# A change to a kernel

A Trainium2 kernel in Tile. Each change is traced through the code before it is run; then its result is given, and at the end why.

## The inputs

From the reference program:

~~~python
D_MODEL = 2048
BATCH = 1
SEQ = 1024
DEPTH = 2
D_MIX = D_MODEL
EPS = 1e-6
SWA_HEAD_DIM = 64
SWA_HEADS = D_MIX // 2 // SWA_HEAD_DIM
SWA_KV_HEADS = 4
SWA_GROUP = SWA_HEADS // SWA_KV_HEADS
SWA_WIDTH = SWA_HEADS * SWA_HEAD_DIM
SWA_KV_WIDTH = SWA_KV_HEADS * SWA_HEAD_DIM
WINDOW = 128
ROT_DIM = SWA_HEAD_DIM // 4
ROPE_THETA = 500000.0
SG_WIDTH = D_MIX // 4
SG_GROUPS = 8
SG_GROUP_DIM = SG_WIDTH // SG_GROUPS
SG_CHUNK = 128
GLA_HEADS = 4
GLA_WIDTH = D_MIX // 4
GLA_DV = GLA_WIDTH // GLA_HEADS
GLA_DK = GLA_DV // 2
GLA_KEY_WIDTH = GLA_HEADS * GLA_DK
GLA_GATE_RANK = 16
GLA_GATE_TAU = 16.0
GLA_CHUNK = 64
IN_SIZES = (SWA_WIDTH, SWA_KV_WIDTH, SWA_KV_WIDTH,
            SG_WIDTH, SG_WIDTH,
            GLA_KEY_WIDTH, GLA_KEY_WIDTH, GLA_WIDTH,
            GLA_GATE_RANK,
            D_MIX)
IN_PROJ_WIDTH = SWA_WIDTH + 2 * SWA_KV_WIDTH + 2 * SG_WIDTH + 2 * GLA_KEY_WIDTH + GLA_WIDTH + GLA_GATE_RANK + D_MIX
_drawn_inputs = setup_inputs
def setup_inputs(seed: int = 0) -> dict:
    key = jax.random.key(seed)
    ks = jax.random.split(key, 17)
    nrm = jax.random.normal
    f32 = jnp.float32
    x = nrm(ks[0], (BATCH, SEQ, D_MODEL), f32)
    c = nrm(ks[1], (BATCH, D_MODEL), f32)
    positions = jax.random.randint(ks[2], (BATCH, 1), 0, 4096, dtype=jnp.int32) + jnp.arange(SEQ, dtype=jnp.int32)[None, :]
    w_mod = nrm(ks[3], (DEPTH, D_MODEL, 3 * D_MODEL), f32) * (0.5 * D_MODEL ** -0.5)
    b_mod = 0.01 * nrm(ks[4], (DEPTH, 3 * D_MODEL), f32)
    g_pre = 1.0 + 0.05 * nrm(ks[5], (DEPTH, D_MODEL), f32)
    g_post = 1.0 + 0.05 * nrm(ks[6], (DEPTH, D_MODEL), f32)
    w_in = nrm(ks[7], (DEPTH, D_MODEL, IN_PROJ_WIDTH), f32) * (D_MODEL ** -0.5)
    w_out = nrm(ks[8], (DEPTH, D_MIX, D_MODEL), f32) * (D_MIX ** -0.5)
    swa_sinks = 0.5 * nrm(ks[9], (DEPTH, SWA_HEADS), f32)
    sg_w = nrm(ks[10], (DEPTH, SG_GROUPS, SG_CHUNK, SG_CHUNK), f32) * (SG_CHUNK ** -0.5)
    sg_b = 1.0 + 0.1 * nrm(ks[11], (DEPTH, SG_GROUPS, SG_CHUNK), f32)
    sg_ln_g = 1.0 + 0.05 * nrm(ks[12], (DEPTH, SG_WIDTH), f32)
    sg_ln_b = 0.02 * nrm(ks[13], (DEPTH, SG_WIDTH), f32)
    gla_w_gate_up = nrm(ks[14], (DEPTH, GLA_GATE_RANK, GLA_KEY_WIDTH), f32) * (GLA_GATE_RANK ** -0.5)
    gla_b_gate = 0.1 * nrm(ks[15], (DEPTH, GLA_KEY_WIDTH), f32)
    gla_norm_g = 1.0 + 0.05 * nrm(ks[16], (DEPTH, GLA_DV), f32)
    return {'x': x, 'c': c, 'positions': positions, 'w_mod': w_mod, 'b_mod': b_mod,
            'g_pre': g_pre, 'g_post': g_post, 'w_in': w_in, 'w_out': w_out, 'swa_sinks': swa_sinks,
            'sg_w': sg_w, 'sg_b': sg_b, 'sg_ln_g': sg_ln_g, 'sg_ln_b': sg_ln_b,
            'gla_w_gate_up': gla_w_gate_up, 'gla_b_gate': gla_b_gate, 'gla_norm_g': gla_norm_g}
def setup_inputs(seed=0):
    import zlib
    import numpy as np
    out = dict(_drawn_inputs(seed))
    spreads = {}
    factors = {'b_mod': 3.028,
     'g_post': 2.672,
     'swa_sinks': 8.0,
     'sg_b': 2.753,
     'sg_ln_g': 7.894,
     'sg_ln_b': 33.546,
     'gla_b_gate': 3.668,
     'gla_norm_g': 3.72}
    for name, (base, spread) in spreads.items():
        noise = np.random.default_rng([zlib.crc32(name.encode()), seed]).standard_normal(out[name].shape)
        drawn = base * np.exp(spread * noise) if base else spread * noise
        out[name] = __import__('jax').numpy.asarray(drawn.astype(out[name].dtype))
    for name, factor in factors.items():
        out[name] = (out[name] * factor).astype(out[name].dtype)
    return out
~~~

## The kernel

This version passes the check below. Parts that the changes do not touch are left out, as marked.

~~~python
from contextlib import ExitStack, contextmanager
import concourse.bass as bass
import concourse.tile as tile
from concourse import mybir
from concourse.masks import make_identity
from concourse._compat import with_exitstack
F32 = mybir.dt.float32
F32R = mybir.dt.float32r
I32 = mybir.dt.int32
U8 = mybir.dt.uint8
AF = mybir.ActivationFunctionType
ALU = mybir.AluOpType
AX = mybir.AxisListType
PSUM = bass.MemoryType.PSUM
DRAM = bass.MemoryType.DRAM
P = 128
D = 2048
SEQ = 1024
DEPTH = 2
NH = 2
H = SEQ // NH
NT = H // P
NK = D // P
KC = 2
EPS = 1e-6
GROUPS = ("kcq", "q0", "q1", "sv", "su", "zb", "cv", "zc", "za0", "za1")
GELU_C = 0.7978845608028654
CAP = -640.0
PRIO = 2000
@with_exitstack
def hybrid_kernel(ctx: ExitStack, tc: tile.TileContext, a, y_out):
    nc = tc.nc
    const = ctx.enter_context(tc.tile_pool(name="const", bufs=1))
    dram = ctx.enter_context(tc.tile_pool(name="dram", bufs=1, space=DRAM))
# ... lines 35 to 52 stand in the diff
    def urgent():
        return tc.high_priority(offset=PRIO)
    @contextmanager
    def later(d):
        tc.cur_priority = tc.cur_priority + d
# ... lines 58 to 64 stand in the diff
        return mx.tile([P, 512], F32, tag="mx", name="mx")
    def pjt():
        return pj.tile([P, 512], F32, tag="pj", name="pj")
    def col(n, name):
        return sm.tile([P, n], F32, tag=name, name=name)
    ident = const.tile([P, P], F32, name="ident")
    make_identity(nc, ident)
    ones = const.tile([P, P], F32, name="ones")
    V.memset(ones, 1.0)
    neg = const.tile([P, P], F32, name="neg")
    V.memset(neg, -1e30)
    amask = const.tile([P, 2, P], F32, name="amask")
    load(amask, a["k_amask"])
    pmask = const.tile([P, P], U8, name="pmask")
    pm32 = t2((P, P), I32)
    load(pm32, a["k_pmask"])
    V.tensor_copy(pmask, pm32)
    gmask = const.tile([P, 4, P], U8, name="gmask")
    gm32 = t2((P, 4, P), I32)
    load(gm32, a["k_gmask"])
# ... lines 85 to 90 stand in the diff
    def rsqrt(out, src, n):
        i = sm.tile([P, n], I32, tag="rq_i", name="rq_i")
        V.tensor_scalar(i, src.bitcast(I32), 1, None, ALU.logical_shift_right)
        V.tensor_scalar(i, i, -1.0, 1597463007.0, ALU.mult, ALU.add)
        yv = i.bitcast(F32)
        for it in range(4):
            w = sm.tile([P, n], F32, tag="rq_w", name="rq_w")
            V.tensor_tensor(w, yv, yv, ALU.mult)
            V.scalar_tensor_tensor(w, w, -0.5, src, ALU.mult, ALU.mult)
            dst = out if it == 3 else sm.tile([P, n], F32, tag="rq_y", name="rq_y")
            V.scalar_tensor_tensor(dst, w, 1.5, yv, ALU.add, ALU.mult)
            yv = dst
    craw = const.tile([P, NK], F32, name="craw")
    load(craw, a["c"])
    sc = const.tile([P, NK], F32, name="sc")
    S.activation(sc, craw, AF.Tanh, scale=0.5)
# ... lines 107 to 130 stand in the diff
                if k == 0:
                    V.tensor_scalar(r, r, two_pi / 4, None, ALU.add)
                V.tensor_scalar(r, r, 3.1415925, -3.1415925, ALU.min, ALU.max)
                S.activation(r, r, AF.Sin)
                if k == 1:
                    V.tensor_scalar(r, r, fcol[:, 1:2], None, ALU.mult)
                load(cs_d[h][k], r)
    acol = [const.tile([P, NK], F32, name=f"acol{l}") for l in range(DEPTH)]
    bcol = [const.tile([P, NK], F32, name=f"bcol{l}") for l in range(DEPTH)]
    mb = [const.tile([P, 2, NK], F32, name=f"mb{l}") for l in range(DEPTH)]
    gpc = [const.tile([P, NK], F32, name=f"gpc{l}") for l in range(DEPTH)]
    gate_d = [[dram.tile([P, 512], F32, name=f"gate{l}_{n}") for n in range(4)] for l in range(DEPTH)]
# ... lines 143 to 178 stand in the diff
        load(bm, a["b_mod"][l:l + 1, 2 * D + n * 512:2 * D + (n + 1) * 512].broadcast_to([P, 512]))
        gp = t2()
        load(gp, a["g_post"][l:l + 1, n * 512:(n + 1) * 512].broadcast_to([P, 512]))
        V.tensor_tensor(bm, ps, bm, ALU.add)
        V.tensor_tensor(bm, bm, gp, ALU.mult)
# ... lines 184 to 199 stand in the diff
        tot = col(NT, "xtot")
        V.tensor_reduce(tot, ss, AX.X, ALU.add)
        V.tensor_scalar(tot, tot, 1.0 / D, EPS, ALU.mult, ALU.add)
        r = const.tile([P, NT], F32, name=f"rstd{l}_{h}")
        rsqrt(r, tot, NT)
        rstd[l, h] = r
    def split(v):
        s = act_p.tile([P, 2, 512], F32R, tag="act", name="act")
# ... lines 208 to 216 stand in the diff
            PE.transpose(pt[:, t * P:(t + 1) * P], xt[:, t], ident)
        v = t2()
        V.tensor_scalar(v, pt, acol[l][:, j:j + 1], bcol[l][:, j:j + 1], ALU.mult, ALU.add)
        return split(v)
    def pieces(src, cols):
        for kc in range(NK // KC):
            raw = wraw_p.tile([P, KC, cols], F32, tag="wraw", name="wraw")
            hl = whl_p.tile([P, 2, KC, cols], F32R, tag="whl", name="whl")
            with urgent():
                load(raw, src[:, kc * KC:(kc + 1) * KC])
                S.copy(hl[:, 0], raw)
                V.tensor_tensor(hl[:, 1], raw, hl[:, 0].bitcast(F32), ALU.subtract)
            for k in range(KC):
                yield kc * KC + k, hl[:, 0, k], hl[:, 1, k]
    def proj_f(src, cols, slots):
        nm = cols // P
        ps = [pjt() for _ in range(nm)]
        for k, whi, wlo in pieces(src, cols):
            xhi, xlo = slots[k][:, 0], slots[k][:, 1]
            for m in range(nm):
                c = slice(m * P, (m + 1) * P)
                PE.matmul(ps[m], lhsT=whi[:, c], rhs=xhi, start=(k == 0), stop=False)
                PE.matmul(ps[m], lhsT=whi[:, c], rhs=xlo, start=False, stop=False)
                PE.matmul(ps[m], lhsT=wlo[:, c], rhs=xhi, start=False, stop=(k == NK - 1))
        return ps
    def proj_t(src, cols, slots):
        ps = [pjt() for _ in range(NT)]
        for k, whi, wlo in pieces(src, cols):
            for t in range(NT):
                c = slice(t * P, (t + 1) * P)
                xhi, xlo = slots[k][:, 0, c], slots[k][:, 1, c]
                o = ps[t][:, :cols]
                PE.matmul(o, lhsT=xhi, rhs=whi, start=(k == 0), stop=False)
                PE.matmul(o, lhsT=xhi, rhs=wlo, start=False, stop=False)
# ... lines 251 to 261 stand in the diff
        V.tensor_tensor(dst, dst, sh, ALU.add)
    def silu2(dst, ps):
        t = t2()
        S.activation(t, ps, AF.Tanh, scale=0.5)
        V.scalar_tensor_tensor(dst, t, 1.0, ps, ALU.add, ALU.mult)
    def gelu2(dst, ps):
        x = t2()
        u = t2()
        with urgent():
            S.copy(x, ps)
        S.activation(u, x, AF.Square)
        V.tensor_scalar(u, u, 0.044715, 1.0, ALU.mult, ALU.add)
        V.tensor_tensor(u, u, x, ALU.mult)
        S.activation(u, u, AF.Tanh, scale=GELU_C)
        V.scalar_tensor_tensor(dst, u, 1.0, x, ALU.add, ALU.mult)
    y_d = [[dram.tile([P, 512], F32, name=f"y{h}_{j}") for j in range(NK)] for h in range(NH)]
    state = {}
    kprev = {}
    vprev = {}
# ... lines 281 to 284 left out
    for l in range(DEPTH):
        s_ = const.tile([P, 16], F32, name=f"nsink{l}")
        load(s_, a["swa_sinks"][l:l + 1].broadcast_to([P, 16]))
        V.tensor_scalar(s_, s_, -1.0, None, ALU.mult)
        nsink.append(s_)
        b_ = const.tile([P, 2], F32, name=f"bgate{l}")
        load(b_, a["gla_b_gate"][l])
        bgate.append(b_)
        w_ = const.tile([16, 256], F32, name=f"wup{l}")
        load(w_, a["gla_w_gate_up"][l])
        wup.append(w_)
        b2_ = const.tile([P, 8], F32, name=f"sgb{l}")
        load(b2_, a["sg_b"][l])
# ... lines 298 to 304 stand in the diff
                sp = mxt().rearrange("p (b k) -> p b k", b=2)
                for b in range(2):
                    n = 2 * bp + b
                    PE.matmul(sp[:, b], lhsT=q[rows, n * P:(n + 1) * P], rhs=kf[j][rows, n * P:n * P + 256],
                              start=True, stop=True)
                first = h == 0 and bp == 0
                if first:
                    G.tensor_copy(M[:, p, 0], neg)
                    S.copy(M[:, p, 1], sp[:, 1, 0:P])
                else:
                    S.copy(M[:, p, 2 * bp:2 * bp + 2], sp[:, :, 0:P])
                V.copy_predicated(M[:, p, 2 * bp:2 * bp + 2], pmask.unsqueeze(1).broadcast_to([P, 2, P]),
                                  sp[:, :, P:2 * P])
        Mf = M.rearrange("p a b k -> p (a b) k")
        mxv = col(8, "at_mx")
        V.tensor_reduce(mxv, Mf, AX.X, ALU.max)
        nm = col(8, "at_nm")
        ns = nsink[l][:, 2 * i:2 * i + 2].unsqueeze(2).broadcast_to([P, 2, NT])
        V.scalar_tensor_tensor(nm.rearrange("p (a b) -> p a b", a=2), mxv.rearrange("p (a b) -> p a b", a=2),
                               -0.125, ns, ALU.mult, ALU.min)
        es = col(8, "at_es")
        V.tensor_tensor(es.rearrange("p (a b) -> p a b", a=2), nm.rearrange("p (a b) -> p a b", a=2), ns, ALU.subtract)
        S.activation(es, es, AF.Exp)
        den = col(8, "at_den")
        for k in range(8):
            S.activation(Mf[:, k], Mf[:, k], AF.Exp, bias=nm[:, k:k + 1], scale=0.125, accum_out=den[:, k:k + 1])
        V.tensor_tensor(den, den, es, ALU.add)
        V.reciprocal(den, den)
        V.tensor_tensor(Mf, Mf, den.unsqueeze(2).broadcast_to([P, 8, P]), ALU.mult)
        pts = []
        for p in range(2):
# ... lines 336 to 342 stand in the diff
        yp = mxt()
        for n in range(NT):
            prev = not (h == 0 and n == 0)
            for w in range(2 if prev else 1):
                for p in range(2):
                    g = 2 * j + p
                    vv = vt[n + 1 - w]
                    PE.matmul(yp[64 * p:64 * p + 64, n * P:(n + 1) * P], lhsT=vv[:, g * 64:g * 64 + 64],
                              rhs=pts[p][:, w, n], start=(w == 0), stop=(w == 1 or not prev))
        yt = t2()
        S.activation(yt, yp, AF.Copy, scale=0.5)
        load(y_d[h][i], yt)
    def tok_to_y(h, ytok, base):
        for c in range(4):
            tp = mxt()
            for n in range(NT):
                PE.transpose(tp[:, n * P:(n + 1) * P], ytok[n][:, c * P:(c + 1) * P], ident)
# ... lines 360 to 371 stand in the diff
        for i in range(2):
            ps = mxt()
            PE.matmul(ps, lhsT=wup[l][:, i * P:(i + 1) * P], rhs=cgT, start=True, stop=True)
            mn = t2()
            V.tensor_scalar(mn, ps, bgate[l][:, i:i + 1], 0.0, ALU.add, ALU.min)
            ab = t2()
            S.activation(ab, ps, AF.Abs, bias=bgate[l][:, i:i + 1])
            S.activation(ab, ab, AF.Exp, scale=-1.0)
            S.activation(ab, ab, AF.Ln, bias=1.0)
            V.scalar_tensor_tensor(mn, mn, CAP, ab, ALU.max, ALU.subtract)
            b = hold()
            V.tensor_tensor_scan(b, rmask, mn, 0.0, ALU.mult, ALU.add)
            bs.append(b)
        return bs
    def gla_scores(l, h, i, cq, ck, b):
        sts = []
        for p in range(2):
            st = hold((P, NT, P))
            G.memset(st, 0.0)
            sts.append(st)
        def level(hs):
            nb = 512 // (2 * hs)
            x = hold()
            bv = b.rearrange("p (n s) -> p n s", s=2 * hs)
            xv = x.rearrange("p (n s) -> p n s", s=2 * hs)
            V.tensor_tensor(xv, bv, bv[:, :, hs - 1:hs].broadcast_to([P, nb, 2 * hs]), ALU.subtract)
            S.activation(x, x, AF.Abs)
            S.activation(x, x, AF.Exp, scale=-1.0 / 16)
            kv = ck.rearrange("p (n s) -> p n s", s=2 * hs)
            qv = cq.rearrange("p (n s) -> p n s", s=2 * hs)
# ... lines 402 to 431 left out
        kk = hold()
        S.activation(kk, dq, AF.Exp, scale=-1.0 / 16)
        S.activation(dq, dq, AF.Exp, scale=1.0 / 16)
# ... lines 435 to 444 left out
        S.activation(qd, b, AF.Exp, scale=1.0 / 16)
# ... lines 446 to 451 left out
        S.activation(kd, kd, AF.Exp, scale=-1.0 / 16)
        V.tensor_tensor(kd, kd, ck, ALU.mult)
        tp = mxt()
# ... lines 455 to 459 left out
    def gla_blocks(l, h, res, cv):
        outs = []
        for n in range(NT):
            op = [mxt() for _ in range(2)]
            c = slice(n * P, (n + 1) * P)
            first = h == 0 and n == 0
            for i in range(2):
                for p in range(2):
                    hd = 2 * i + p
                    r = slice(64 * p, 64 * p + 64)
                    sts, qd, el, kt = res[i]
                    oc = op[p][:, i * P:(i + 1) * P]
                    if not first:
                        PE.matmul(oc, lhsT=qd[r, c], rhs=state[l][r, i], start=True, stop=False)
                    PE.matmul(oc, lhsT=sts[p][:, n], rhs=cv[n][:, hd * P:(hd + 1) * P], start=first, stop=True)
            if not (h == NH - 1 and n == NT - 1):
                sp = mxt()
                for i in range(2):
                    for p in range(2):
                        hd = 2 * i + p
                        PE.matmul(sp[64 * p:64 * p + 64, i * P:(i + 1) * P], lhsT=res[i][3][:, n, 64 * p:64 * p + 64],
                                  rhs=cv[n][:, hd * P:(hd + 1) * P], start=True, stop=True)
                st = sm.tile([P, 2, P], F32, tag="gstate", name="gstate")
                if first:
                    V.tensor_copy(st.rearrange("p a b -> p (a b)"), sp[:, 0:2 * P])
                else:
                    for i in range(2):
                        V.scalar_tensor_tensor(st[:, i], state[l][:, i], res[i][2][:, n:n + 1], sp[:, i * P:(i + 1) * P],
                                               ALU.mult, ALU.add)
                state[l] = st
            ob = hold((P, 4, P))
            for p in range(2):
                S.copy(ob.rearrange("p (i q) d -> p i q d", q=2)[:, :, p], op[p][:, 0:2 * P].rearrange("p (i d) -> p i d", i=2))
            outs.append(ob)
        ss = sm.tile([P, NT, 4], F32, tag="gss", name="gss")
        for n in range(NT):
            for hd in range(4):
                junk = t2((P, P))
                S.activation(junk, outs[n][:, hd], AF.Square, accum_out=ss[:, n, hd:hd + 1])
        ssf = ss.rearrange("p n h -> p (n h)")
        V.tensor_scalar(ssf, ssf, 1.0 / P, EPS, ALU.mult, ALU.add)
        rs = sm.tile([P, NT, 4], F32, tag="grs", name="grs")
        rsqrt(rs.rearrange("p n h -> p (n h)"), ssf, 16)
        for n in range(NT):
            V.tensor_tensor(outs[n], outs[n], rs[:, n].unsqueeze(2).broadcast_to([P, 4, P]), ALU.mult)
        return outs
    def in_phase(l, h, slots, between):
        W = a["w_in"]
# ... lines 508 to 553 stand in the diff
        for n in range(NT):
            gelu2(vn[n], ps[n])
            st = col(6, "ln_st")
            V.bn_stats(st, vn[n])
            V.bn_aggr(mv[:, n], st)
        var = col(NT, "ln_var")
        V.tensor_scalar(var.unsqueeze(2), mv[:, :, 1:2], 4.0 * EPS, None, ALU.add)
        rs = col(NT, "ln_rs")
        rsqrt(rs, var, NT)
        lng = hold()
        load(lng, a["sg_ln_g"][l:l + 1].broadcast_to([P, 512]))
        lnb = hold()
        load(lnb, a["sg_ln_b"][l:l + 1].broadcast_to([P, 512]))
        for n in range(NT):
            V.tensor_scalar(vn[n], vn[n], mv[:, n, 0:1], rs[:, n:n + 1], ALU.subtract, ALU.mult)
            V.tensor_tensor(vn[n], vn[n], lng, ALU.mult)
            V.tensor_tensor(vn[n], vn[n], lnb, ALU.add)
        between("sv")
        ps = proj_t(gi["su"], 512, slots)
        uz = []
        for n in range(NT):
            t = hold()
            gelu2(t, ps[n])
            uz.append(t)
        between("su")
# ... lines 579 to 585 stand in the diff
            t = hold((P, 4, P))
            load(t, a["sg_w"][l, :, 4 * k:4 * k + 4])
            G.affine_select(t, t, pattern=[[0, 4], [1, P]], compare_op=ALU.is_ge, fill=0.0, base=0, channel_multiplier=-1)
            sgw.append(t)
        for n in range(NT):
            ps_ = mxt()
            for g in range(8):
                PE.matmul(ps_[:, g * 64:(g + 1) * 64], lhsT=sgw[g // 4][:, g % 4], rhs=vn[n][:, g * 64:(g + 1) * 64],
                          start=True, stop=True)
            pv = ps_.rearrange("p (g c) -> p g c", c=64)
            V.tensor_tensor(vn[n].rearrange("p (g c) -> p g c", c=64), pv,
                            sgb[l].unsqueeze(2).broadcast_to([P, 8, 64]), ALU.add)
# ... lines 598 to 632 stand in the diff
                for m in range(4):
                    i = 4 * g + m
                    s = hold()
                    silu2(s, ps[m])
                    yt = t2()
                    load(yt, y_d[h][i])
                    V.tensor_tensor(s, s, yt, ALU.mult)
                    ys[i] = split(s)
        ps = proj_f(gi["za0"], 512, slots)
        ya(0)
        ps = proj_f(gi["za1"], 512, slots)
        with urgent():
            for i in range(8, 16):
                yt = t2()
                load(yt, y_d[h][i])
                ys[i] = split(yt)
        ya(1)
        between("za1")
        return [ys[i] for i in (0, 1, 2, 3, 8, 9, 10, 11, 12, 13, 14, 15, 4, 5, 6, 7)]
    def out_phase(l, h, ys, between):
# ... lines 653 to 659 stand in the diff
                for t in range(NT):
                    junk = t2()
                    S.activation(junk, ps[t], AF.Square, accum_out=ss[:, t, n:n + 1])
                    o = hold()
                    V.tensor_tensor(o, ps[t], gt, ALU.mult)
                    og[t, n] = o
            if n == 2:
                between()
        tot = col(NT, "xtot")
        V.tensor_reduce(tot, ss, AX.X, ALU.add)
        V.tensor_scalar(tot, tot, 1.0 / D, EPS, ALU.mult, ALU.add)
        ro = col(NT, "ro")
        rsqrt(ro, tot, NT)
        sx = sm.tile([P, NT, 4], F32, tag="xss4", name="xss4")
# ... lines 674 to 681 stand in the diff
                    r0 = h * H + t * P
# ... lines 683 to 716 stand in the diff
            if k + 1 < len(phases):
                l2, h2 = phases[k + 1]
                with urgent():
                    for j in range(NK):
# ... lines 721 to 729 stand in the diff
    heads = []
    for t in range(8):
        j, r = divmod(t, 4)
        heads += [(2 * j) * 4 + r, (2 * j + 1) * 4 + r]
    qc = np.concatenate([np.arange(h * 64, h * 64 + 64) for h in heads])
    w = i["w_in"]
    def ktiles(cols):
        m = w[:, :, cols]
        return m.reshape(L, 16, P, -1).transpose(0, 2, 1, 3)
    r = np.arange
    cols = {
        "kcq": np.concatenate([r(1024, 1280), r(2560, 2816)]),
        "q0": qc[:512], "q1": qc[512:],
        "sv": r(2048, 2560), "su": r(1536, 2048), "zb": r(4624, 5136),
        "cv": r(3072, 3584), "zc": r(5136, 5648),
# ... lines 745 to 747 left out
    o["w_in"] = np.stack([ktiles(cols[g]) for g in GROUPS], axis=1)
    o["w_vcg"] = ktiles(np.concatenate([r(1280, 1536), r(3584, 3600)]))
    o["w_ck"] = ktiles(r(2816, 3072))
    rows = np.concatenate([qc[:512], r(1024, 2048), qc[512:]])
    o["w_out"] = i["w_out"][:, rows].reshape(L, 16, P, 4, 512).transpose(0, 3, 2, 1, 4)
# ... lines 753 to 761 stand in the diff
    o["g_post"] = i["g_post"]
    o["swa_sinks"] = i["swa_sinks"][:, heads]
    o["sg_w"] = i["sg_w"].transpose(0, 3, 1, 2)
    o["sg_b"] = i["sg_b"].transpose(0, 2, 1)
    o["sg_ln_g"] = i["sg_ln_g"]
    o["sg_ln_b"] = i["sg_ln_b"]
    o["gla_w_gate_up"] = i["gla_w_gate_up"]
    o["gla_b_gate"] = i["gla_b_gate"].reshape(L, 2, P).transpose(0, 2, 1)
    o["gla_norm_g"] = i["gla_norm_g"]
    k, q = np.meshgrid(r(P), r(P), indexing="ij")
    o["k_amask"] = np.stack([k <= q, k > q], axis=1).astype(np.float32)
    o["k_pmask"] = (q <= k).astype(np.int32)
    def lev(hs):
# ... lines 775 to 780 stand in the diff
    o["k_fcol"] = np.stack([freq, sign], axis=1).astype(np.float32)
    return o
def kernel(**inputs):
    import numpy as _np
    import concourse.bacc as _bacc
# ... lines 786 to 791 left out
    for name in _INS:
        a = _np.ascontiguousarray(laid[name])
        arrays[f"in_{name}_dram"] = a
        args[name] = nc.dram_tensor(f"in_{name}_dram", a.shape, _mybir.dt.from_np(a.dtype), kind="ExternalInput").ap()
    out = nc.dram_tensor("out_0_dram", (1, SEQ, D), _mybir.dt.float32, kind="ExternalOutput").ap()
# ... lines 797 to 800 left out
~~~

## The check

Each version is built for the chip and then run in the instruction-level simulator with its race detector on. The run must end, and the outputs must be finite and agree with the reference within bounds. A version can fail by a data race, a semaphore race, a deadlock, NaN or inf, wrong values, a read of memory that it has not written, or a refusal by the build. The simulator fills memory that was never written with NaN and refuses most reads of bytes that still belong to an earlier tile. Tile gives a tile its slot at its first write; tiles of one tag take their slots in the order in which the code first writes them, while other ready work may be reordered; a deadlock over slots is found when the kernel is built.

## Change 1, to the kernel above

~~~diff
--- before.py
+++ after.py
@@ -35,18 +35,11 @@
     act_p = ctx.enter_context(tc.tile_pool(name="act", bufs=17))
     wraw_p = ctx.enter_context(tc.tile_pool(name="wraw", bufs=3))
     whl_p = ctx.enter_context(tc.tile_pool(name="whl", bufs=3))
-    hold_p = ctx.enter_context(tc.tile_pool(name="hold", bufs=18))
-    t2_p = ctx.enter_context(tc.tile_pool(name="t2", bufs=7))
-    gp_p = ctx.enter_context(tc.tile_pool(name="gp", bufs=2))
-    cs_p = ctx.enter_context(tc.tile_pool(name="cs", bufs=1))
-    kf_p = ctx.enter_context(tc.tile_pool(name="kf", bufs=3))
-    v_p = ctx.enter_context(tc.tile_pool(name="v", bufs=6))
-    m_p = ctx.enter_context(tc.tile_pool(name="m", bufs=1))
-    pt_p = ctx.enter_context(tc.tile_pool(name="pt", bufs=2))
-    wm_p = ctx.enter_context(tc.tile_pool(name="wm", bufs=3))
+    t2_p = ctx.enter_context(tc.tile_pool(name="t2", bufs=6))
     sm = ctx.enter_context(tc.tile_pool(name="sm", bufs=2))
-    pj = ctx.enter_context(tc.tile_pool(name="pj", bufs=5, space=PSUM))
-    mx = ctx.enter_context(tc.tile_pool(name="mx", bufs=3, space=PSUM))
+    pj = ctx.enter_context(tc.tile_pool(name="pj", bufs=6, space=PSUM))
+    mx = ctx.enter_context(tc.tile_pool(name="mx", bufs=2, space=PSUM))
+    pools = {}
     V, S, G, PE = nc.vector, nc.scalar, nc.gpsimd, nc.tensor
     def load(out, in_):
         nc.sync.dma_start(out=out, in_=in_)
@@ -58,7 +51,7 @@
         yield
         tc.cur_priority = max(tc.cur_priority - d, 0)
     def hold(shape=(P, 512), dt=F32):
-        return hold_p.tile(list(shape), dt, tag="hold", name="hold")
+        return pools["hold"].tile(list(shape), dt, tag="hold", name="hold")
     def t2(shape=(P, 512), dt=F32):
         return t2_p.tile(list(shape), dt, tag="t2", name="t2")
     def mxt():
@@ -85,6 +78,8 @@
     V.tensor_copy(gmask, gm32)
     fcol = const.tile([P, 2], F32, name="fcol")
     load(fcol, a["k_fcol"])
+    sel = const.tile([P, 1], F32, name="sel")
+    load(sel, a["k_sel"])
     rmask = const.tile([P, 512], F32, name="rmask")
     V.memset(rmask, 1.0)
     V.memset(rmask.rearrange("p (b t) -> p b t", t=P)[:, :, 0:1], 0.0)
@@ -107,24 +102,24 @@
     V.scalar_tensor_tensor(sc, sc, 1.0, craw, ALU.add, ALU.mult)
     V.tensor_scalar(sc, sc, 0.5, None, ALU.mult)
     cs_d = [[dram.tile([P, H], F32, name=f"cs{h}_{k}") for k in range(2)] for h in range(NH)]
-    def rope_tables():
+    def rope_tables(pool):
         two_pi = 6.283185307179586
         c1 = 6.28125
         c2 = 0.00193500518798828125
         c3 = two_pi - c1 - c2
         magic = 12582912.0
         for h in range(NH):
-            pi_ = t2((P, H), I32)
+            pi_ = pool.tile([P, H], I32, name="rt_pi")
             load(pi_, a["positions"][0:1, h * H:(h + 1) * H].broadcast_to([P, H]))
-            ang = t2((P, H))
+            ang = pool.tile([P, H], F32, name="rt_ang")
             V.tensor_copy(ang, pi_)
             V.tensor_scalar(ang, ang, fcol[:, 0:1], None, ALU.mult)
             for k in range(2):
-                n = t2((P, H))
+                n = pool.tile([P, H], F32, name="rt_n")
                 V.tensor_scalar(n, ang, 1.0 / two_pi, 0.25 if k == 0 else 0.0, ALU.mult, ALU.add)
                 V.tensor_scalar(n, n, magic, None, ALU.add)
                 V.tensor_scalar(n, n, magic, None, ALU.subtract)
-                r = t2((P, H))
+                r = pool.tile([P, H], F32, name="rt_r")
                 V.scalar_tensor_tensor(r, n, -c1, ang, ALU.mult, ALU.add)
                 V.scalar_tensor_tensor(r, n, -c2, r, ALU.mult, ALU.add)
                 V.scalar_tensor_tensor(r, n, -c3, r, ALU.mult, ALU.add)
@@ -143,36 +138,43 @@
     for l in range(DEPTH):
         load(mb[l], a["b_mod_col"][l])
         load(gpc[l], a["g_pre"][l])
-    def mod_step(l, j):
-        accs = None
+    def mod_columns(l, c, acc, vec):
+        ps = mxt()
+        for s in range(4):
+            PE.matmul(ps[:, s:s + 1], lhsT=acc[:, s * P:(s + 1) * P], rhs=vec, start=True, stop=True)
+        for k in range(2):
+            j = 2 * c + k
+            V.tensor_tensor(bcol[l][:, j:j + 1], ps[:, 2 * k:2 * k + 1], mb[l][:, 0, j:j + 1], ALU.add)
+            t = col(1, "mod_t")
+            V.tensor_tensor(t, ps[:, 2 * k + 1:2 * k + 2], mb[l][:, 1, j:j + 1], ALU.add)
+            V.scalar_tensor_tensor(acol[l][:, j:j + 1], t, 1.0, gpc[l][:, j:j + 1], ALU.add, ALU.mult)
+    def mod_pe(l, c, pool, scb):
+        ps = mxt()
         for q in range(8):
-            w = wm_p.tile([P, 2, 2, P], F32, tag="wm", name="wm")
-            load(w, a["w_mod_s"][l, j, :, 2 * q:2 * q + 2])
+            w = pool.tile([P, 2, 512], F32, name="wm0", bufs=7)
+            load(w, a["w_mod"][l, c, :, 2 * q:2 * q + 2])
             for kk in range(2):
                 k = 2 * q + kk
-                wv = w[:, kk].rearrange("p s c -> p (s c)")
-                if accs is None:
-                    accs = t2((P, 2 * P))
-                    V.tensor_scalar(accs, wv, sc[:, k:k + 1], None, ALU.mult)
-                else:
-                    V.scalar_tensor_tensor(accs, wv, sc[:, k:k + 1], accs, ALU.mult, ALU.add)
-        ps = mxt()
-        for s in range(2):
-            PE.matmul(ps[:, s:s + 1], lhsT=accs[:, s * P:(s + 1) * P], rhs=ones[:, 0:1], start=True, stop=True)
-        V.tensor_tensor(bcol[l][:, j:j + 1], ps[:, 0:1], mb[l][:, 0, j:j + 1], ALU.add)
-        t = col(1, "mod_t")
-        V.tensor_tensor(t, ps[:, 1:2], mb[l][:, 1, j:j + 1], ALU.add)
-        V.scalar_tensor_tensor(acol[l][:, j:j + 1], t, 1.0, gpc[l][:, j:j + 1], ALU.add, ALU.mult)
-    def mod_gate(l, n):
-        acc = None
-        for q in range(16):
-            w = wm_p.tile([P, 512], F32, tag="wm", name="wm")
-            load(w, a["w_mod_g"][l, n, :, q])
-            if acc is None:
-                acc = t2()
-                V.tensor_scalar(acc, w, sc[:, q:q + 1], None, ALU.mult)
+                r = 32 * (k % 4)
+                PE.matmul(ps[r:r + 32, :], lhsT=scb[:, k], rhs=w[:, kk], start=(k < 4), stop=(k >= 12))
+        acc = pool.tile([P, 512], F32, name="mod_acc", bufs=2)
+        S.copy(acc, ps)
+        mod_columns(l, c, acc, sel)
+    def mod_start(l, c):
+        acc = pools["ma"].tile([P, 512], F32, tag="ma", name="ma")
+        for k in range(NK):
+            w = pools["wm"].tile([P, 512], F32, tag="wm", name="wm")
+            load(w, a["w_mod"][l, c, :, k])
+            if k == 0:
+                V.tensor_scalar(acc, w, sc[:, k:k + 1], None, ALU.mult)
             else:
-                V.scalar_tensor_tensor(acc, w, sc[:, q:q + 1], acc, ALU.mult, ALU.add)
+                V.scalar_tensor_tensor(acc, w, sc[:, k:k + 1], acc, ALU.mult, ALU.add)
+        return l, c, acc
+    def mod_finish(l, c, acc):
+        if c < 8:
+            mod_columns(l, c, acc, ones[:, 0:1])
+            return
+        n = c - 8
         ps = mxt()
         PE.matmul(ps, lhsT=ones, rhs=acc, start=True, stop=True)
         bm = t2()
@@ -184,16 +186,19 @@
         load(gate_d[l][n], bm)
     rstd = {}
     xsrc = {}
-    x1_d = [[dram.tile([P, NT, P], F32, name=f"x1_{h}_{j}") for j in range(NK)] for h in range(NH)]
+    x1_d = [[dram.tile([4, P, NT, P], F32, name=f"x1_{h}_{n}") for n in range(4)] for h in range(NH)]
     def x_tile(l, h, j):
-        return a["x"][h, j] if l == 0 else x1_d[h][j]
-    def x_stats(h):
-        ss = sm.tile([P, NT, NK], F32, tag="xss", name="xss")
+        return a["x"][h, j] if l == 0 else x1_d[h][j // 4][j % 4]
+    def x_row(l, h, n, t):
+        src = a["x"][h, 4 * n:4 * n + 4] if l == 0 else x1_d[h][n]
+        return src[:, :, t].rearrange("j p c -> p j c")
+    def x_stats(h, tile_of):
+        ss = sm.tile([P, NT, NK], F32, tag="xss", name="xss", bufs=1)
         for j in range(NK):
-            xt = t2((P, NT, P))
+            xt = tile_of()
             load(xt, x_tile(0, h, j))
             for t in range(NT):
-                junk = t2((P, P))
+                junk = sm.tile([P, P], F32, tag="junk", name="junk")
                 S.activation(junk, xt[:, t], AF.Square, accum_out=ss[:, t, j:j + 1])
         finish_stats(0, h, ss)
     def finish_stats(l, h, ss):
@@ -208,9 +213,10 @@
         S.copy(s[:, 0], v)
         V.tensor_tensor(s[:, 1], v, s[:, 0].bitcast(F32), ALU.subtract)
         return s
-    def h_fill(l, h, j):
-        xt = t2((P, NT, P))
-        load(xt, x_tile(l, h, j))
+    def h_fill(l, h, j, xt=None):
+        if xt is None:
+            xt = t2((P, NT, P))
+            load(xt, x_tile(l, h, j))
         V.tensor_tensor(xt, xt, rstd[l, h].unsqueeze(2).broadcast_to([P, NT, P]), ALU.mult)
         pt = mxt()
         for t in range(NT):
@@ -251,11 +257,8 @@
                 PE.matmul(o, lhsT=xlo, rhs=whi, start=False, stop=(k == NK - 1))
         return ps
     swap = [i + 8 if i < 8 else i - 8 if i < 16 else i for i in range(32)]
-    def rope(dst, ps, cst):
-        raw = t2()
+    def rope(dst, raw, cst):
         sh = t2()
-        with urgent():
-            S.copy(raw, ps)
         V.stream_shuffle(sh, raw, swap)
         V.tensor_tensor(dst, raw, cst[0], ALU.mult)
         V.tensor_tensor(sh, sh, cst[1], ALU.mult)
@@ -298,7 +301,7 @@
         sgb.append(b2_)
     def attention(l, h, i, q, kf, vt):
         j = i // 4
-        M = m_p.tile([P, 2, NT, P], F32, tag="M", name="M")
+        M = pools["m"].tile([P, 2, NT, P], F32, tag="M", name="M")
         for bp in range(2):
             for p in range(2):
                 rows = slice(64 * p, 64 * p + 64)
@@ -336,7 +339,7 @@
             tp = mxt()
             for n in range(NT):
                 PE.transpose(tp[:, n * P:(n + 1) * P], M[:, p, n], ident)
-            pt = pt_p.tile([P, 2, NT, P], F32, tag="PT", name="PT")
+            pt = pools["pt"].tile([P, 2, NT, P], F32, tag="PT", name="PT")
             V.tensor_tensor(pt, tp.rearrange("p (n q) -> p n q", n=NT).unsqueeze(1).broadcast_to([P, 2, NT, P]),
                             amask.unsqueeze(2).broadcast_to([P, 2, NT, P]), ALU.mult)
             pts.append(pt)
@@ -360,12 +363,10 @@
             yt = t2()
             S.copy(yt, tp)
             load(y_d[h][base + c], yt)
-    def gates(l, cg_ps, cgT_unused=None):
+    def gates(l, cg):
         tp = mxt()
         for n in range(NT):
-            cg = col(16, "cg")
-            S.copy(cg, cg_ps[n])
-            PE.transpose(tp[0:16, n * P:(n + 1) * P], cg, ident)
+            PE.transpose(tp[0:16, n * P:(n + 1) * P], cg[n], ident)
         cgT = t2((16, 512))
         S.copy(cgT, tp[0:16, :])
         bs = []
@@ -508,46 +509,64 @@
         gi = {n: W[l, k] for k, n in enumerate(GROUPS)}
         cst = []
         for k in range(2):
-            t = cs_p.tile([P, H], F32, tag=f"cs{k}", name=f"cs{k}")
+            t = pools["cs"].tile([P, H], F32, tag=f"cs{k}", name=f"cs{k}")
             load(t, cs_d[h][k])
             cst.append(t)
+        def evac(n, tile_of, ps, scale=1.0):
+            out = []
+            with urgent():
+                for m in range(n):
+                    t = tile_of()
+                    if scale == 1.0:
+                        S.copy(t, ps[m])
+                    else:
+                        S.activation(t, ps[m], AF.Copy, scale=scale)
+                    out.append(t)
+            return out
         ps = proj_f(gi["kcq"], 512, slots)
-        kf = []
+        kf = [pools["kf"].tile([P, P + H], F32, tag="kf", name="kf") for _ in range(2)]
+        kraw = evac(2, t2, ps)
+        cq = evac(2, hold, ps[2:], 0.125)
         for j in range(2):
-            k_ = kf_p.tile([P, P + H], F32, tag="kf", name="kf")
             if h == 0:
-                V.memset(k_[:, 0:P], 0.0)
+                V.memset(kf[j][:, 0:P], 0.0)
             else:
-                V.tensor_copy(k_[:, 0:P], kprev[l][j][:, H:H + P])
-            rope(k_[:, P:], ps[j], cst)
-            kf.append(k_)
+                V.tensor_copy(kf[j][:, 0:P], kprev[l][j][:, H:H + P])
+            rope(kf[j][:, P:], kraw[j], cst)
         kprev[l] = kf
-        cq = []
-        for i in range(2):
-            t = hold()
-            with urgent():
-                S.activation(t, ps[2 + i], AF.Copy, scale=0.125)
-            cq.append(t)
+        ck = evac(2, hold, proj_f(a["w_ck"][l], 256, slots))
         between("kcq")
         ps = proj_t(a["w_vcg"][l], 272, slots)
-        vt = [vprev.get(l)]
-        cgs = []
-        for n in range(NT):
-            t = v_p.tile([P, 256], F32, tag="v", name="v")
+        vt = evac(4, lambda: pools["v"].tile([P, 272], F32, tag="v", name="v"), [p_[:, 0:272] for p_ in ps])
+        vt = [vprev.get(l)] + vt
+        vprev[l] = vt[-1]
+        b = gates(l, [t[:, 256:272] for t in vt[1:]])
+        res = [gla_scores(l, h, i, cq[i], ck[i], b[i]) for i in range(2)]
+        between("vcg")
+        def q_group(g):
+            ps = proj_f(gi[f"q{g}"], 512, slots)
+            qs = evac(4, lambda: pools["q"].tile([P, 512], F32, tag="q", name="q"), ps)
+            for m in range(4):
+                rope(qs[m], qs[m], cst)
+                attention(l, h, 4 * g + m, qs[m], kf, vt)
+            between(f"q{g}")
+        q_group(0)
+        cv = evac(4, hold, proj_t(gi["cv"], 512, slots))
+        outs = gla_blocks(l, h, res, cv)
+        between("cv")
+        q_group(1)
+        ps = proj_t(gi["zc"], 512, slots)
+        gn = hold()
+        load(gn.rearrange("p (h d) -> p h d", h=4), a["gla_norm_g"][l:l + 1].unsqueeze(1).broadcast_to([P, 4, P]))
+        for n in range(NT):
+            t = t2()
             with urgent():
-                S.copy(t, ps[n][:, 0:256])
-            vt.append(t)
-            cgs.append(ps[n][:, 256:272])
-        vprev[l] = vt[-1]
-        b = gates(l, cgs)
-        between("vcg")
-        for g in range(2):
-            ps = proj_f(gi[f"q{g}"], 512, slots)
-            for m in range(4):
-                q = t2()
-                rope(q, ps[m], cst)
-                attention(l, h, 4 * g + m, q, kf, vt)
-            between(f"q{g}")
+                silu2(t, ps[n])
+            V.scalar_tensor_tensor(t, t, 0.5, gn, ALU.mult, ALU.mult)
+            of = outs[n].rearrange("p h d -> p (h d)")
+            V.tensor_tensor(of, of, t, ALU.mult)
+        tok_to_y(h, [o.rearrange("p h d -> p (h d)") for o in outs], 12)
+        between("zc")
         ps = proj_t(gi["sv"], 512, slots)
         vn = [hold() for _ in range(NT)]
         mv = sm.tile([P, NT, 2], F32, tag="ln_mv", name="ln_mv")
@@ -579,7 +598,8 @@
         ps = proj_t(gi["zb"], 512, slots)
         for n in range(NT):
             t = t2()
-            silu2(t, ps[n])
+            with urgent():
+                silu2(t, ps[n])
             V.scalar_tensor_tensor(uz[n], uz[n], 0.25, t, ALU.mult, ALU.mult)
         sgw = []
         for k in range(2):
@@ -598,35 +618,6 @@
             V.tensor_tensor(vn[n], vn[n], uz[n], ALU.mult)
         tok_to_y(h, vn, 8)
         between("zb")
-        ps = proj_f(a["w_ck"][l], 256, slots)
-        ck = []
-        for i in range(2):
-            t = hold()
-            with urgent():
-                S.copy(t, ps[i])
-            ck.append(t)
-        res = [gla_scores(l, h, i, cq[i], ck[i], b[i]) for i in range(2)]
-        between("ck")
-        ps = proj_t(gi["cv"], 512, slots)
-        cv = []
-        for n in range(NT):
-            t = hold()
-            with urgent():
-                S.copy(t, ps[n])
-            cv.append(t)
-        outs = gla_blocks(l, h, res, cv)
-        between("cv")
-        ps = proj_t(gi["zc"], 512, slots)
-        gn = hold()
-        load(gn.rearrange("p (h d) -> p h d", h=4), a["gla_norm_g"][l:l + 1].unsqueeze(1).broadcast_to([P, 4, P]))
-        for n in range(NT):
-            t = t2()
-            silu2(t, ps[n])
-            V.scalar_tensor_tensor(t, t, 0.5, gn, ALU.mult, ALU.mult)
-            of = outs[n].rearrange("p h d -> p (h d)")
-            V.tensor_tensor(of, of, t, ALU.mult)
-        tok_to_y(h, [o.rearrange("p h d -> p (h d)") for o in outs], 12)
-        between("zc")
         ys = {}
         def ya(g):
             with urgent():
@@ -653,7 +644,7 @@
         og = {}
         ss = sm.tile([P, NT, 4], F32, tag="oss", name="oss")
         for n in range(4):
-            gt = gp_p.tile([P, 512], F32, tag="gp", name="gp")
+            gt = pools["gp"].tile([P, 512], F32, tag="gp", name="gp")
             load(gt, gate_d[l][n])
             ps = proj_t(a["w_out"][l, n], 512, ys)
             with urgent():
@@ -674,8 +665,7 @@
         for n in range(4):
             for t in range(NT):
                 xr = t2()
-                for c in range(4):
-                    load(xr[:, c * P:(c + 1) * P], x_tile(l, h, 4 * n + c)[:, t])
+                load(xr.rearrange("p (j c) -> p j c", j=4), x_row(l, h, n, t))
                 o = og[t, n]
                 V.scalar_tensor_tensor(o, o, ro[:, t:t + 1], xr, ALU.mult, ALU.add)
                 if l == DEPTH - 1:
@@ -683,34 +673,35 @@
                     load(y_out[0, r0:r0 + P, n * 512:(n + 1) * 512], o)
                 else:
                     S.activation(xr, o, AF.Square, accum_out=sx[:, t, n:n + 1])
-                    for c in range(4):
-                        load(x1_d[h][4 * n + c][:, t], o[:, c * P:(c + 1) * P])
+                    load(x_row(l + 1, h, n, t), o.rearrange("p (j c) -> p j c", j=4))
         if l < DEPTH - 1:
             finish_stats(l + 1, h, sx)
-    x_stats(0)
     slots = []
-    for j in range(NK):
-        mod_step(0, j)
-        slots.append(h_fill(0, 0, j))
-    with later(300):
-        rope_tables()
+    with tc.tile_pool(name="start", bufs=1) as st:
+        xts = [st.tile([P, NT, P], F32, name=f"x0_{j}") for j in range(NK)]
+        scb = st.tile([P, NK, 32], F32, name="scb")
+        V.tensor_copy(scb, sc.unsqueeze(2).broadcast_to([P, NK, 32]))
+        it = iter(xts)
+        x_stats(0, lambda: next(it))
+        rope_tables(st)
+        for c in range(8):
+            mod_pe(0, c, st, scb)
+            for j in (2 * c, 2 * c + 1):
+                slots.append(h_fill(0, 0, j, xts[j]))
+    for name, bufs in (("hold", 18), ("gp", 2), ("cs", 1), ("kf", 3), ("v", 6), ("q", 4), ("m", 1), ("pt", 2), ("wm", 3),
+                       ("ma", 2)):
+        pools[name] = ctx.enter_context(tc.tile_pool(name=name, bufs=bufs))
+    todo = [(0, 8 + n) for n in range(4)] + [(1, c) for c in range(12)]
+    doing = []
     phases = [(l, h) for l in range(DEPTH) for h in range(NH)]
     for k, (l, h) in enumerate(phases):
         def between(name, l=l, h=h):
-            if (l, h) == (0, 0):
-                if name == "kcq":
-                    with later(1000):
-                        for n in range(4):
-                            mod_gate(0, n)
-                if name == "q0":
-                    with later(1000):
-                        x_stats(1)
-            if (l, h) == (0, 1) and name == "kcq":
-                with later(3000):
-                    for j in range(NK):
-                        mod_step(1, j)
-                    for n in range(4):
-                        mod_gate(1, n)
+            while doing:
+                mod_finish(*doing.pop(0))
+            if todo:
+                doing.append(mod_start(*todo.pop(0)))
+            if (l, h) == (0, 0) and name == "zb":
+                x_stats(1, lambda: pools["wm"].tile([P, NT, P], F32, tag="wm", name="wm"))
         ys = in_phase(l, h, slots, between)
         nxt = []
         def fill(k=k):
@@ -721,9 +712,9 @@
                         nxt.append(h_fill(l2, h2, j))
         out_phase(l, h, ys, fill)
         slots = nxt
-_INS = ["x", "c", "positions", "w_mod_s", "w_mod_g", "b_mod", "b_mod_col", "g_pre", "g_post", "w_in", "w_vcg", "w_ck",
+_INS = ["x", "c", "positions", "w_mod", "b_mod", "b_mod_col", "g_pre", "g_post", "w_in", "w_vcg", "w_ck",
         "w_out", "swa_sinks", "sg_w", "sg_b", "sg_ln_g", "sg_ln_b", "gla_w_gate_up", "gla_b_gate", "gla_norm_g",
-        "k_amask", "k_pmask", "k_gmask", "k_fcol"]
+        "k_amask", "k_pmask", "k_gmask", "k_fcol", "k_sel"]
 def layout(i):
     import numpy as np
     L = DEPTH
@@ -753,9 +744,11 @@
     o["x"] = i["x"].reshape(NH, NT, P, 16, P).transpose(0, 3, 2, 1, 4)
     o["c"] = i["c"].reshape(16, P).T
     o["positions"] = i["positions"]
-    wm = i["w_mod"].reshape(L, 16, P, 3, 16, P)
-    o["w_mod_s"] = wm[:, :, :, 0:2].transpose(0, 4, 2, 1, 3, 5)
-    o["w_mod_g"] = i["w_mod"].reshape(L, 16, P, 3, 4, 512)[:, :, :, 2].transpose(0, 3, 2, 1, 4)
+    wm = i["w_mod"].reshape(L, 16, P, 3 * D)
+    shift, scale, gate = (wm[..., k * D:(k + 1) * D] for k in range(3))
+    ss = np.stack([shift.reshape(L, 16, P, 8, 2, P), scale.reshape(L, 16, P, 8, 2, P)], axis=5)
+    chunks = np.concatenate([ss.reshape(L, 16, P, 8, 512), gate.reshape(L, 16, P, 4, 512)], axis=3)
+    o["w_mod"] = chunks.transpose(0, 3, 2, 1, 4)
     o["b_mod"] = i["b_mod"]
     o["b_mod_col"] = i["b_mod"].reshape(L, 3, 16, P)[:, 0:2].transpose(0, 3, 1, 2)
     o["g_pre"] = i["g_pre"].reshape(L, 16, P).transpose(0, 2, 1)
@@ -775,6 +768,7 @@
         return (k // (2 * hs) == q // (2 * hs)) & (k % (2 * hs) < hs) & (q % (2 * hs) >= hs)
     o["k_gmask"] = np.stack([lev(64) | lev(32) | lev(16), lev(8), lev(4), (k // 4 == q // 4) & (k <= q)],
                             axis=1).astype(np.int32)
+    o["k_sel"] = (r(P) % 32 == 0).astype(np.float32).reshape(P, 1)
     d = r(P) % 64
     freq = np.where(d < 16, 500000.0 ** (-(d % 8) * 0.125), 0.0)
     sign = np.where(d < 8, -1.0, np.where(d < 16, 1.0, 0.0))
~~~

### Trace

1. Hunks in order.
   - Pools: `hold`, `gp`, `cs`, `kf`, `v`, `m`, `pt`, `wm` move to a dictionary opened later; `t2` goes 7 to 6, `pj` 5 to 6, `mx` 3 to 2.
   - `hold()` reads `pools`. New const `sel`.
   - `rope_tables` takes a pool.
   - `mod_step` and `mod_gate` become `mod_columns`, `mod_pe`, `mod_start`, `mod_finish`.
   - `x1_d` is regrouped four tiles to one; `x_row` is new; `x_stats` takes a tile maker and a `junk` tag in `sm`.
   - `h_fill` may take a loaded tile; `rope` takes SBUF input; `gates` takes SBUF slices.
   - `in_phase`: `evac`, `q` pool, `v` tiles of 272 columns, gla moved ahead of sv.
   - `out_phase` loads and stores by row.
   - Driver: a `start` pool, then ten pools, then todo/doing.
   - Layout: `w_mod` in 12 chunks, `k_sel`.

2. PSUM budget: 6 + 2 tiles of [P, 512] F32, 2 KiB each, make 8 banks of 8. The sum closes exactly.

3. Does `mx` with two slots deadlock in `gla_blocks`? For n = 0, `op` takes both slots and `sp = mxt()` is the third tile, with its first write before `S.copy(ob..., op[p]...)` in code order. That copy depends on the op matmuls and a `hold` slot, not on `sp`, so it can be scheduled while `sp` waits. For n = 1 op[0] takes op[1]'s former slot, and op[1] waits for the state update that reads `sp`. That update needs a second `gstate` slot, and two exist. At n = 3 of h = 1 no `sp` is made. No printed cycle appears. Whether `gla_scores` keeps more than two `mx` tiles open lies in lines 402 to 431, 435 to 444 and 455 to 459, left out.

4. `mod_pe` arithmetic. `PE.matmul(ps[r:r + 32, :], lhsT=scb[:, k], rhs=w[:, kk], start=(k < 4), stop=(k >= 12))`: k = 0 writes rows 0–31, k = 1 rows 32–63, k = 3 rows 96–127, each with start. k = 4 returns to rows 0–31 and accumulates; k = 15 stops rows 96–127. Does the start of k = 1 clear the bits of k = 0? The Trainium skill's PSUM page makes the zero region bank × written quadrants, so the four groups stay independent. Start partitions 0, 32, 64, 96 are the column tiles that the TensorE page names. All 32 rows of a quadrant are equal, and `sel` picks rows 0, 32, 64, 96, so `mod_columns` sums the four partial sums once. `k_sel` is (128, 1), matching `sel`, which is loaded before use.

5. Column order. `np.stack(..., axis=5)` on (L,16,P,8,2,P) gives (L,16,P,8,2,2,P), so within a chunk the offset is (2k + s)·128. `ps[:, 2 * k:2 * k + 1]` is shift and `2 * k + 1` scale for j = 2c + k. Chunk 0 gives j = 0, 1; chunk 7 gives 14, 15. Gate chunks 8 to 11 match `n = c - 8`. `w_mod` becomes (L,12,P,16,512), and `[l, c, :, k]` is [P, 512], as the tile is.

6. Are the modulation values there before their readers? `between` starts (0,8) at "kcq", finishes it at "vcg" and starts (0,9). (0,11) starts at "cv" and, by list order kcq, vcg, q0, cv, q1, is finished at q1, well before `load(gt, gate_d[l][n])`. Twelve layer-1 chunks follow across later calls: phase (0,0) has kcq, vcg, q0, cv, q1, zc, sv, su, zb, za1 and fill's call site. Of the 16 entries 10 start in phase (0,0) and the remaining 6 in phase (0,1), with the last finished at its seventh call. The fill for (1,0) runs in the out phase of (0,1), later. `rstd[0, 1]` is made at "zb" of (0,0), before that phase's fill reads it.

7. `x_row`: source [4, P, NT, P] indexed `[:, :, t]` is (4, P, P), rearranged to p, j, c; the tile side is split with j = 4. At n = 3, t = 3 it reads j = 12..15 in layer 0. `x1_d[h][j // 4][j % 4]` gives [P, NT, P] as `h_fill` wants. Shapes agree.

8. `rope(qs[m], qs[m], cst)`: `stream_shuffle(sh, raw)` reads raw into another tile before the in-place multiply by cst[0]; the sum uses `sh`. The in-place multiply has identical input and output addresses. Fine. `evac` on slices `p_[:, 0:272]` writes [P, 272] tiles; `PE.transpose` then reads columns 256–271, which are written.

9. Space. The sums, per partition, in bytes, need adding since four new tags arrived.
   - Outer pools: act 17 × 4096 = 69632; wraw 3 × 4096 = 12288; whl 3 × 8192 = 24576; t2 6 × 2048 = 12288. Sum 118784.
   - Late pools: hold 18 × 2048 = 36864; gp 4096; cs two tags 4096; kf 3 × 2560 = 7680; v 6 × 1088 = 6528; q 4 × 2048 = 8192; m 4096; pt 2 × 4096 = 8192; wm 3 × 2048 = 6144; ma 4096. Sum 89984.
   - Together 208768.
   - const: ident, ones, neg 1536; amask 1024; pmask 128; gmask 512; rmask 2048; wup 2048; the small columns about 1050. About 8350.
   - sm: gstate 2048, junk 1024, xss 256, the rest about 1600. About 4900.
   - Total about 222000 bytes, near 217 KiB.

10. Is that over? The Trainium skill's SBUF page gives 224 KiB active and about 208 KiB (212992 bytes) usable after the descriptor scratch. The total exceeds this by about 9000 bytes. Leaving out all of sm still leaves 208768 + 8350 = 217118, over by more than 4,000. The scratch alone could rescue it, since 224 KiB is 229376; how the builder object is made lies in lines 786 to 791, left out.

11. Check the method on the passing code: outer pools then 104 KiB for act, wraw, whl, plus hold 36, t2 14, gp 4, cs 4, kf 7.5, v 6, m 4, pt 8, wm 6 = 193.5 KiB; const and sm bring about 206 KiB. That is just inside 208. The change takes 2 KiB off t2 and adds q 8, ma 4 and 0.4 in v, a net of 10.4 KiB, besides `junk`.

12. Does closing `start` help? Start holds xts 32768, scb 2048, the four rope tiles 8192, wm0 7 × 4096 = 28672 and mod_acc 4096, in all 75776. With the outer pools, const and sm that is about 203 KiB, which fits. It is closed before the ten late pools open, so those 75776 bytes are already credited in step 9. The late set is larger by 14208 bytes and none of it is freed before the end, because each is entered on `ctx`.

13. Weighing. The arithmetic of modulation, the ordering of chunks, PSUM quadrants and the printed slot orders closed. The late pools' sum stands about 9 KiB over the usable space, a fault independent of schedule and met at the build, before any instruction runs. A hidden `mx` cycle in `gla_scores` would be second. The forecast is a refusal for lack of SBUF, with the unseen builder settings as the main doubt.

Verdict before the run: the build refuses it (chance of passing: 22 in 100).

### Result

The version was refused by the build.

~~~text
ValueError: Not enough space for pool "wm" with 6 kb per partition, max_allocated=0 in MemoryType.SB. There was 0.71875 kb per partition left
  Pool allocated at kernel.py:693
  line 792, in kernel: hybrid_kernel(tc, args, out)
~~~

## Trying a fix

Steps 9 to 12 found this: the late pools exceed SBUF. Pool "wm" asks 6 KiB with 0.71875 left, and "ma" behind it needs 4 more, so 9.28125 KiB must go. Single slots for gp and ma, two for q and wm, return 10.

~~~diff
--- before.py
+++ after.py
@@ -689,6 +689,6 @@
             for j in (2 * c, 2 * c + 1):
                 slots.append(h_fill(0, 0, j, xts[j]))
-    for name, bufs in (("hold", 18), ("gp", 2), ("cs", 1), ("kf", 3), ("v", 6), ("q", 4), ("m", 1), ("pt", 2), ("wm", 3),
-                       ("ma", 2)):
+    for name, bufs in (("hold", 18), ("gp", 1), ("cs", 1), ("kf", 3), ("v", 6), ("q", 2), ("m", 1), ("pt", 2), ("wm", 2),
+                       ("ma", 1)):
         pools[name] = ctx.enter_context(tc.tile_pool(name=name, bufs=bufs))
     todo = [(0, 8 + n) for n in range(4)] + [(1, c) for c in range(12)]
~~~

The pools now end with 0.71875 KiB spare. The third q tile waits for the first attention, which needs no later q. `mod_finish` reads the old `ma` tile before `mod_start` writes a new one, and each gate tile is released by its own four multiplies. The space closes by arithmetic; the risk is a second fault that the refusal hid, above all an `mx` cycle with two slots in the left-out lines of `gla_scores`. Chance of passing: 76 in 100.

The patched version passed the check.

The pass confirms that the four cuts fit the pools and leave no slot deadlock; whether `mx` comes near one in the left-out lines stays unshown, and the patched version was not run on a chip. The patch cures the fault. It gives up the second gate buffer, one weight buffer, the spare `ma` slot and half of the `q` buffers that free `pj` early. No cut was tested alone. Dropping one of the two `junk` buffers would return only 0.5 KiB, which with the 0.71875 KiB spare does not replace any of these cuts.

## Why change 1 failed

A pool keeps all its slots from its opening to its closing, and those open together must fit in the roughly 208 KiB per partition that the Trainium skill's SBUF page calls usable. Each late pool is entered on `ctx`, so none gives way to the next. Before the change the kernel fitted because it had no `q` or `ma` pool and its `v` tiles held 256 columns.

On a chip. The build refuses this version, so no program exists and nothing reaches a chip.

The trace in hindsight. The forecast was right. Steps 9 and 10 decided it: about 222000 bytes against about 208 KiB, some 9000 over, where the message together with `ma` gives 9504. Step 12 supported it.

Step 6 has one false item: its list of starting points ends "and fill's call site", but `fill` only calls `h_fill`; the calls that start a chunk are the ten names before it, as its own count of 10 uses, and the `between()` in `out_phase` is `fill` itself.

Steps 3 and 10 left doubts on left-out lines. The result fits a usable space near 208 KiB, not 224, since `const` and `sm` take about 13 KiB. The possible `mx` cycle of steps 3 and 13 is not a fault: the patched version keeps `mx` at two and passes.

To carry over. When a change adds pools or tags to a kernel already near the SBUF limit, add up in bytes every pool open at the same time, constants included, against about 208 KiB, crediting only pools that have closed.
